# A change to a kernel

A Trainium2 kernel in raw Bass. Each change is traced through the code before it is run; then its result is given, and at the end why.

## The inputs

From the reference program:

~~~python
D_MODEL = 1024
BATCH = 1
SEQ = 1024
DEPTH = 2
DEC_BATCH = 8
DEC_SEQ = 1
PAST_LEN = 4096
PAGE_SIZE = 128
N_MIXERS = 2
N_CONV_LAYERS = (DEPTH + 1) // 2
N_ATTN_LAYERS = DEPTH // 2
CONV_WIDTH = 3
N_HEADS = 8
QK_NOPE_DIM = 128
QK_ROPE_DIM = 64
V_HEAD_DIM = 128
Q_LORA_RANK = 384
KV_LORA_RANK = 256
D_FF = 2816
ROPE_THETA = 10000.0
RMS_EPS = 1e-6
Q_BLOCK = 128
N_MOD = 6
ATTN_SCALE = (QK_NOPE_DIM + QK_ROPE_DIM) ** -0.5
kernel_name = 'hybrid_shortconv_mla_convffn_step'
~~~

The reference program's inputs, by name, type and shape:

~~~text
x_prompt: float32 [1, 1024, 1024]
x_sample: float32 [8, 1, 1024]
cache_kv_latent: float32 [1, 320, 128, 256]
cache_k_rope: float32 [1, 320, 128, 64]
state_mixconv: float32 [1, 8, 2, 1024]
state_ffnconv: float32 [2, 8, 2, 2816]
page_table: int32 [8, 32]
c_prompt: float32 [1, 1024]
c_sample: float32 [8, 1024]
mod_w: float32 [2, 1024, 6144]
mod_b: float32 [2, 6144]
norm_mix_pre: float32 [2, 1024]
norm_mix_post: float32 [2, 1024]
norm_ffn_pre: float32 [2, 1024]
norm_ffn_post: float32 [2, 1024]
sc_w_in: float32 [1, 1024, 3072]
sc_conv_w: float32 [1, 3, 1024]
sc_w_out: float32 [1, 1024, 1024]
mla_w_qa: float32 [1, 1024, 384]
mla_qa_norm: float32 [1, 384]
mla_w_qb: float32 [1, 384, 1536]
mla_w_kva: float32 [1, 1024, 320]
mla_kv_norm: float32 [1, 256]
mla_w_kvb: float32 [1, 256, 2048]
mla_w_o: float32 [1, 1024, 1024]
ffn_w_in: float32 [2, 1024, 5632]
ffn_conv_w: float32 [2, 3, 2816]
ffn_conv_b: float32 [2, 2816]
ffn_w_out: float32 [2, 2816, 1024]
~~~

## The kernel

This version passes the check below. Parts that the changes do not touch are left out, as marked.

~~~python
from contextlib import ExitStack, contextmanager
import numpy as np
import concourse.bass as bass
from concourse import mybir
F32 = mybir.dt.float32
F32R = mybir.dt.float32r
BF16 = mybir.dt.bfloat16
I32 = mybir.dt.int32
ALU = mybir.AluOpType
ACT = mybir.ActivationFunctionType
AX = mybir.AxisListType
P = 128
D = 1024
KD = D // P
TP = 1024
NS = 8
T = TP + NS
KT_TOK = TP // P
F = 2816
KF = F // P
UC, NU = T // 3, 3
DC, ND = T // 4, 4
PL = TP - (ND - 1) * DC
H = 8
DN, DR, DV = 128, 64, 128
QR, KR = 384, 256
KQ, KC = QR // P, KR // P
# ... lines 28 to 37 left out
class Tally:
    def __init__(self, n=0):
        self.n, self.loops = n, []
    def __call__(self, more=0):
        value = self.n + more
        for i, per in self.loops:
            value = i * per + value
        return value
    def add(self, k=1):
        self.n += k
def wait(eng, sem, value):
    if isinstance(value, int) and value <= 0:
        return
    eng.wait_ge(sem, value)
@contextmanager
def loop(eng, trips, per):
    entry = {t: t.n for t in per}
    with eng.Fori(0, trips) as i:
        for t, k in per.items():
            t.loops.append((i, k))
        yield i
    for t, k in per.items():
        assert t.n - entry[t] == k, (t.n - entry[t], k)
        t.n += (trips - 1) * k
        t.loops.pop()
def build(nc, ins, outs):
    (x_prompt, x_sample, cache_lat, cache_pe, state_mix, state_ffn, page_table, c_prompt, c_sample, mod_w, mod_b,
# ... lines 65 to 71 stand in the diff
    def arena(size):
        at = room[0]
        room[0] += (size + 31) // 32 * 32
        return at
    names = set()
    def at(name, shape, off, dt=F32):
        assert name not in names
        names.add(name)
        return nc.alloc_sbuf_tensor_at(name, shape, dt, offset=off, align_bytes=8)
    T4, D4 = T * 4, DC * 4
    A_X = arena(KD * T4)
    A_H = arena(2 * KD * T4)
# ... lines 84 to 90 stand in the diff
    h_hi = at("h_hi", [P, KD, T], A_H, F32R)
    h_lo = at("h_lo", [P, KD, T], A_H + KD * T4, F32R)
    WB = KD * P * 4
    w_raw = [at(f"w_raw{s}", [P, KD, P], A_W + s * WB) for s in range(3)]
    w_hi = [at(f"w_hi{s}", [P, KD, P], A_W + (3 + s) * WB, F32R) for s in range(3)]
# ... lines 96 to 102 stand in the diff
    def small(name, shape, dt=F32):
        n = int(np.prod(shape[1:])) * (2 if dt == BF16 else 4)
        off = c0[0]
# ... lines 106 to 125 left out
    off = A_A
    xs_in = at("xs_in", [NS, D], off); off += D * 4
    c_in = at("c_in", [MLANES, D], off); off += D * 4
# ... lines 129 to 135 stand in the diff
    off = A_A
# ... lines 137 to 152 stand in the diff
    qn_lo = at("qn_lo", [P, KQ, T], off, F32R); off += KQ * T4
    latn = at("latn", [P, KC, T], off); off += KC * T4
# ... lines 155 to 163 left out
    rsm = at("rsm", [P, T], A_O + KQ * T4)
# ... lines 165 to 171 stand in the diff
    qpes = at("qpes", [DR, NS, H], off); off += 256
    lats = at("lats", [P, KC, NS], off); off += KC * 32
# ... lines 174 to 183 stand in the diff
    kT = [at(f"kT{i}", [P, 3, 512], off + i * 6144) for i in range(2)]; off += 2 * 6144
# ... lines 185 to 191 stand in the diff
        ps = ctx.enter_context(nc.psum_tensor("ps", [P, 8, 512], F32))
        def bank(b):
            return ps[:, b, :]
        def upset(s):
            return ps[:, 3 * s:3 * s + NU, 0:UC]
        def chunked(ap):
            return ap.rearrange("p (c n) -> p c n", c=NU)
        def sem(name):
            return ctx.enter_context(nc.semaphore(name))
# ... lines 201 to 208 left out
        raw_ready = [sem(f"raw_ready{s}") for s in range(3)]
        hi_ready = [sem(f"hi_ready{s}") for s in range(3)]
        w_ready = [sem(f"w_ready{s}") for s in range(3)]
# ... lines 212 to 220 stand in the diff
        dve_step, act_step = sem("dve_step"), sem("act_step")
        tab_in, kvb_in = sem("tab_in"), sem("kvb_in")
        qn_r, lat_r, kpe_r = sem("qn_r"), sem("lat_r"), sem("kpe_r")
        qn_t = sem("qn_t")
        tok_t, tok_e, tok_out = sem("tok_t"), sem("tok_e"), [sem("tok_out0"), sem("tok_out1")]
        qpe_r, qlat_r = sem("qpe_r"), sem("qlat_r")
# ... lines 227 to 232 stand in the diff
        kt_mm, kt_ea, kt_ed, sc_mm = sem("kt_mm"), sem("kt_ea"), sem("kt_ed"), sem("sc_mm")
        ch_pe, ch_dve, ch_act, dpv, olat_r = sem("ch_pe"), sem("ch_dve"), sem("ch_act"), sem("dpv"), sem("olat_r")
        neg_ready, wv_in, ov_mm, ov_e, ov_out = (sem("neg_ready"), sem("wv_in"), sem("ov_mm"), sem("ov_e"),
                                                 sem("ov_out"))
# ... lines 237 to 244 stand in the diff
        @block.sync
        def _(sp):
            raws = [Tally() for _ in range(3)]
            def load(slot, dst, src):
                wait(sp, w_ready[slot], raws[slot]())
                sp.dma_start(dst, src).then_inc(raw_ready[slot], 16)
                raws[slot].add()
# ... lines 252 to 281 left out
            with loop(sp, KD - 1, {raws[0]: 1, raws[1]: 1, raws[2]: 1}) as i:
# ... lines 283 to 302 stand in the diff
                load(m, w_raw[m][:], block_cols(w_kva, m * P))
            src = w_kva.rearrange("(k p) m -> p k m", p=P)
            wait(sp, w_ready[2], raws[2]())
# ... lines 306 to 337 left out
            with loop(sp, NS // 2, {seqs: 2}) as i:
                for u in range(2):
# ... lines 340 to 348 left out
                    with sp.Fori(0, NPG) as j:
# ... lines 350 to 352 left out
                        sp.dma_start(pgr[u][:, bass.ds(j, 1), :],
                                     cache_pe[bass.ds(page, 1)].rearrange("a p c -> p a c")).then_inc(pg_in[u], 16)
            sp.wait_ge(dpv, NS + 2)
            for c in range(KC):
# ... lines 357 to 365 stand in the diff
                    sp.dma_start(y_prompt[t * P:(t + 1) * P, :], y_tok[t % 2][:]).then_inc(y_out[t % 2], 16)
# ... lines 367 to 371 left out
        def _(pool):
# ... lines 373 to 378 left out
            pool.affine_select(out=mask_b[:], in_=mask_b[:], compare_op=ALU.is_ge, fill=NEG, base=0,
# ... lines 380 to 417 stand in the diff
# ... lines 418 to 420 left out
                pool.dma_start(dp, tok[t % 2][0:n, KR:KR + DR]).then_inc(tok_out[t % 2], 16)
            with loop(pool, H, {}) as h:
# ... lines 423 to 440 stand in the diff
            pool.wait_ge(tok_out[1], 16 * 8)
        @block.scalar
        def _(act):
            splits = [Tally() for _ in range(3)]
            raw_n = [Tally() for _ in range(3)]
            pres, steps, roots = Tally(), Tally(), Tally()
            def hi_split(s, k, dmas=1):
                raw_n[s].add(16 * dmas)
                act.wait_ge(raw_ready[s], raw_n[s]())
                wait(act, w_done[s], splits[s]())
                act.activation(w_hi[s][:, 0:k, :], w_raw[s][:, 0:k, :], ACT.Copy).then_inc(hi_ready[s], 1)
                splits[s].add()
            def split_next(blocks):
                for b in blocks:
                    hi_split(*b)
# ... lines 456 to 482 left out
            for d in range(ND):
                if d:
                    act.wait_ge(h_ready, d)
# ... lines 486 to 522 stand in the diff
                        act.wait_ge(x_done, pres(1))
                    evac(0, 2)
                    if prev_cols is not None and not last_norm:
                        pre_squares(prev_cols)
                    tiles(2, 4)
                    evac(2, 4)
                    tiles(4, 6)
                    evac(4, 6)
                    if prev_cols is not None:
                        if last_norm:
                            pres.add()
# ... lines 534 to 556 stand in the diff
                    pres.add()
                else:
                    pre_squares(cols)
# ... lines 560 to 565 stand in the diff
                def body(j, blocks, parity):
                    for s in range(n_slots):
# ... lines 568 to 571 left out
                        if s == 0:
                            wait(act, conv_done, convs())
                            act.activation(chunked(a_sb[:, 2:2 + T]), upset(parity), ACT.Copy
                                           ).then_inc(set_free[parity], 1)
                            convs.add()
                            if ffn_layer is not None:
# ... lines 578 to 588 stand in the diff
                    body(n - 1, nxt, 0)
                else:
# ... lines 591 to 593 left out
                    body(None, own, 0)
# ... lines 595 to 606 stand in the diff
                if m < 3:
                    hi_split(s, KD, 3 if m == 2 else 1)
                dst = q_raw[:, m, :] if m < KQ else l_raw[:, m - KQ, :]
# ... lines 610 to 625 left out
            def head(more):
# ... lines 627 to 660 left out
# ... lines 661 to 667 stand in the diff
# ... lines 668 to 697 left out
# ... lines 698 to 708 stand in the diff
# ... lines 709 to 714 left out
        def _(dve):
# ... lines 716 to 722 stand in the diff
            def settle():
                dve.wait_ge(dve_step, steps())
            def lo_split(s, k, dmas=1):
                dve.wait_ge(hi_ready[s], splits[s](1))
                dve.tensor_tensor(w_lo[s][:, 0:k, :], w_raw[s][:, 0:k, :], w_hi[s][:, 0:k, :].bitcast(F32),
                                  ALU.subtract).then_inc(w_ready[s], 1)
                splits[s].add()
# ... lines 730 to 736 stand in the diff
# ... lines 737 to 829 left out
            dve.sem_inc(x_done, ND)
# ... lines 831 to 857 stand in the diff
                        if nxt_norm is not None:
                            sum_squares(sq[:], rs[:])
# ... lines 860 to 878 stand in the diff
                    sum_squares(sq[:], rs[:])
                    pre_norm(*nxt_norm, cols, True)
            STEP_POST, STEP_PRE = 5, 5
# ... lines 882 to 892 left out
            def tails_out(kt, t0):
                for g in range(-(-kt // 4)):
                    n = min(4, kt - 4 * g)
                    dve.wait_ge(tail_t_done, t0 + g + 1)
# ... lines 897 to 906 stand in the diff
            f0, f1 = Tally(), Tally()
            def mixer(j, parity, own):
# ... lines 909 to 925 left out
                if own:
                    lo_split(2, KD)
# ... lines 928 to 939 stand in the diff
            with loop(dve, KD // 2 - 2, {splits[0]: 2, splits[1]: 2, splits[2]: 2, f0: 3, f1: 3, conv_n: 2,
# ... lines 941 to 943 left out
# ... lines 944 to 955 stand in the diff
                def body(j, own):
                    lo_split(0, KD) if own else dve.wait_ge(w_done[0], splits[0]())
                    f0.add()
                    dve.wait_ge(set_free[0], f0())
                    conv(j, vec[:, 2 + l, :], KF, prev_ffn[:, l])
# ... lines 961 to 984 stand in the diff
            dve.wait_ge(w_done[2], splits[2]())
# ... lines 986 to 1023 left out
            for t in range(KT_TOK + 1):
                n = P if t < KT_TOK else NS
                dve.wait_ge(tok_t, t + 1)
# ... lines 1027 to 1033 stand in the diff
                    lo_split(1, KQ)
# ... lines 1035 to 1054 left out
                def norm(q):
                    u = q % 2
                    dve.wait_ge(e_ready, h8(q + 1))
                    step(dve.reciprocal(st[:, 6 + u, 0:1], st[:, 4 + u, 0:1]))
# ... lines 1059 to 1071 stand in the diff
            dve.wait_ge(sn_mm, 1)
# ... lines 1073 to 1117 left out
            with loop(dve, NS // 2 - 1, {groups: 16, seqs: 12, seqs3: 6, dpvs: 2, acts_n: 2, steps: 2,
                                         vns[0]: 32, vns[1]: 32}) as i:
# ... lines 1120 to 1138 stand in the diff
            pe.sem_inc(mod_mm, 2)
            pe.sem_inc(dpv, 2)
# ... lines 1141 to 1197 left out
            def product(slot, ks, rhs, outs_, first=True, last=True):
                pe.wait_ge(w_ready[slot], uses[slot](1))
                uses[slot].add()
                for o, (hi, lo) in zip(outs_, rhs):
                    for n, k in enumerate(ks):
                        f_, l_ = first and n == 0, last and n == len(ks) - 1
                        pe.matmul(o, w_hi[slot][:, n, :], hi(k), start=f_, stop=False)
                        pe.matmul(o, w_hi[slot][:, n, :], lo(k), start=False, stop=False)
                        ins = pe.matmul(o, w_lo[slot][:, n, :], hi(k), start=False, stop=l_)
                ins.then_inc(w_done[slot], 1)
# ... lines 1208 to 1210 left out
            def up_product(slot, s, kt=KD, hi=None, lo=None):
# ... lines 1212 to 1242 stand in the diff
                if norm_next:
                    stat_chunk()
            evs = Tally()
# ... lines 1246 to 1262 left out
            with loop(pe, KD // 2 - 1, {uses[0]: 2, uses[1]: 2, uses[2]: 2, f[0]: 3, f[1]: 3}):
# ... lines 1264 to 1270 stand in the diff
                    up_product(0, 0)
# ... lines 1272 to 1278 stand in the diff
            pe.wait_ge(set_free[0], f[0]())
# ... lines 1280 to 1349 left out
                def values(half):
                    pe.wait_ge(p_t_e, h8(4 * half + 4))
                    n = 4 * half + 4
                    for k in range(n):
                        c = max(0, k - 4 * half) * P
                        ins = pe.matmul(bank(6 + half)[:, c:512], v_sb[:, k, :], p_t[:, k, c:512], start=k == 0,
                                        stop=k >= 4 * half, skip_group_check=True)
                    ins.then_inc(pv_mm, 1)
# ... lines 1358 to 1434 left out
            for h in range(H):
                for k in range(KC):
# ... lines 1437 to 1447 stand in the diff
                wait(pe, yt_e, n - 3)
# ... lines 1449 to 1460 left out
_SHAPES = [(1, TP, D), (NS, 1, D), (1, 1, TP, KR), (1, 1, TP, DR), (1, NS, 1, KR), (1, NS, 1, DR), (1, 1, 2, D),
# ... lines 1462 to 1468 stand in the diff
    return np.ascontiguousarray(np.concatenate([cos, cos, -sin, sin]).astype(np.float32))
def kernel(**inputs):
# ... lines 1471 to 1484 left out
    for name, shape in _OUTS:
        outs.append(nc.dram_tensor(f"out_{name}", shape, F32, kind="ExternalOutput").ap())
# ... lines 1487 to 1489 left out
~~~

## The check

Each version is built for the chip and then run in the instruction-level simulator with its race detector on. The run must end, and the outputs must be finite and agree with the reference within bounds. A version can fail by a data race, a semaphore race, a deadlock, NaN or inf, wrong values, a read of memory that it has not written, or a refusal by the build. The simulator fills memory that was never written with NaN and refuses most reads of bytes that still belong to an earlier tile.

## Change 1, to the kernel above

~~~diff
--- before.py
+++ after.py
@@ -65,7 +65,7 @@
      n_mix_pre, n_mix_post, n_ffn_pre, n_ffn_post, sc_w_in, sc_conv_w, sc_w_out, w_qa, qa_norm, w_qb, w_kva,
      kv_norm, w_kvb, w_o, ffn_w_in, ffn_conv_w, ffn_conv_b, ffn_w_out, rope_tab) = ins
     (y_prompt, y_sample, lat_p, pe_p, lat_s, pe_s, mix_p, mix_s, ffn_p, ffn_s) = outs
-    mid_d = nc.dram_tensor("mid_d", (F, T), F32).ap()
+    mid_d = nc.dram_tensor("mid_d", (2, F, T), F32).ap()
     snew_d = nc.dram_tensor("snew_d", (NS, NS * H), F32).ap()
     base = (nc.sbuf_base + 63) // 64 * 64
     room = [base]
@@ -84,7 +84,6 @@
     A_W = arena(9 * KD * P * 4)
     A_A = arena(2 * KF * D4)
     A_O = arena(2 * KD * D4)
-    A_S = arena(2 * D4)
     A_C = arena(12 * 1024)
     assert room[0] <= nc.sbuf_usable_end, (room[0], nc.sbuf_usable_end)
     xT = at("xT", [P, KD, T], A_X)
@@ -96,7 +95,6 @@
     w_lo = [at(f"w_lo{s}", [P, KD, P], A_W + (6 + s) * WB, F32R) for s in range(3)]
     act_hi = at("act_hi", [P, KF, DC], A_A, F32R)
     act_lo = at("act_lo", [P, KF, DC], A_A + KF * D4, F32R)
-    stage = [at(f"stage{i}", [P, DC], A_S + i * D4) for i in range(2)]
     o_sb = at("o_sb", [P, KD, DC], A_O)
     sq = at("sq", [P, KD, DC], A_O + KD * D4)
     c0 = [A_C]
@@ -129,7 +127,7 @@
     packs = at("packs", [P, 4, P], off); off += 4 * P * 4
     mix_in = at("mix_in", [2 * NS, D], off); off += D * 4
     ffn_in = at("ffn_in", [2 * NS, 2, F], off); off += 2 * F * 4
-    assert off <= A_S
+    assert off <= A_O
     csil = at("csil", [MLANES, D], A_O)
     csT = at("csT", [P, KD, MLANES], A_O + D * 4)
     ptmp = at("ptmp", [P, KF, NS], A_O + D * 4 + 512)
@@ -137,16 +135,17 @@
     a_sb = at("a_sb", [P, 2 + T], off); off += (2 + T) * 4 + 24
     y_sb = at("y_sb", [P, T], off); off += T4
     g_sb = at("g_sb", [P, T], off); off += T4
+    g_parts = at("g_parts", [P, 2, T], off, F32R); off += 2 * T4
     tail = at("tail", [P, KF, TAIL], off); off += KF * TAIL * 4 + 16
     tail_t = at("tail_t", [TAIL, F], off); off += F * 4
-    assert off <= A_S
+    assert off <= A_O
     off = A_A
     q_raw = at("q_raw", [P, KQ, T], off); off += KQ * T4
     l_raw = at("l_raw", [P, KC, T], off); off += KC * T4
     tab = at("tab", [P, T], off); off += T4
     p_t = at("p_t", [P, KT_TOK, 512], off); off += KT_TOK * 2048
     kvb = at("kvb", [P, KC, DN + DV], off); off += KC * (DN + DV) * 4
-    assert off <= A_S
+    assert off <= A_O
     tok = [at(f"tok{i}", [P, KR + DR], A_A + i * 1280) for i in range(2)]
     off = A_H
     qn_hi = at("qn_hi", [P, KQ, T], off, F32R); off += KQ * T4
@@ -165,7 +164,7 @@
     varm = at("varm", [P, T], A_H + 2 * KQ * T4 + KC * T4 + T4)
     rootm = at("rootm", [P, T], A_H + 2 * KQ * T4 + KC * T4 + 2 * T4)
     off = A_O
-    oh = [at(f"oh{i}", [P, 512], off + i * 2048) for i in range(2)]; off += 4096
+    oh = [at(f"oh{i}", [P, 2, 512], off + i * 4096, F32R) for i in range(2)]; off += 8192
     rope1 = at("rope1", [DR, T], off); off += T4
     st = at("st", [P, 8, 2], off); off += 64
     qlat = at("qlat", [P, KC, NS, H], off); off += KC * 256
@@ -174,10 +173,10 @@
     kpes = at("kpes", [DR, NS], off); off += 32
     sx = at("sx", [NS, NS * H], off); off += 256
     olat = at("olat", [P, KC, H, NS], off); off += KC * 256
-    ovs = at("ovs", [P, H, NS], off); off += 256
+    ovs = at("ovs", [P, 2, H, NS], off, F32R); off += 512
     dm = at("dm", [P, 8 * 6], off); off += 192
     ptab = at("ptab", [1, NS * NPG], off, I32); off += NS * NPG * 4
-    assert off <= A_S
+    assert off <= A_C
     pg = [at(f"pg{i}", [P, NPG, KR], A_H + i * NPG * KR * 4) for i in range(2)]
     off = A_A
     pgr = [at(f"pgr{i}", [P, NPG, DR], off + i * NPG * DR * 4) for i in range(2)]; off += 2 * NPG * DR * 4
@@ -185,7 +184,7 @@
     s_sb = [at(f"s_sb{i}", [P, NPG + 1, H], off + i * 1056) for i in range(2)]; off += 2112
     e_sb = [at(f"e_sb{i}", [P, NPG + 1, H], off + i * 1056) for i in range(2)]; off += 2112
     vnew = [at(f"vnew{i}", [1, KR], off + i * 1024) for i in range(2)]; off += 2048
-    assert off <= A_S
+    assert off <= A_O
     y_tok = [at(f"y_tok{i}", [P, D], A_H + i * D * 4) for i in range(2)]
     wv = at("wv", [P, KC, H, DV], A_A)
     with ExitStack() as ctx:
@@ -212,9 +211,9 @@
         w_done = [sem(f"w_done{s}") for s in range(3)]
         set_free = [sem("set_free0"), sem("set_free1")]
         conv_done, act_done, g_ready, g_out = sem("conv_done"), sem("act_done"), sem("g_ready"), sem("g_out")
+        gh_ready, gl_ready = sem("gh_ready"), sem("gl_ready")
         tail_ready, tail_t_done, tail_e, tail_out = sem("tail_ready"), sem("tail_t_done"), sem("tail_e"), sem("tail_out")
-        st_ready = [sem("st_ready0"), sem("st_ready1")]
-        ah_ready, act_ready = sem("ah_ready"), sem("act_ready")
+        act_in = [sem(f"act_in{n}") for n in range(3)]
         var_ready, root_ready = sem("var_ready"), sem("root_ready")
         sq_ready, ss_ready, stat_ready = sem("sq_ready"), sem("ss_ready"), sem("stat_ready")
         x_done, t_ready, hh_ready, h_ready = sem("x_done"), sem("t_ready"), sem("hh_ready"), sem("h_ready")
@@ -227,6 +226,7 @@
         kv_mm, kv_e = sem("kv_mm"), sem("kv_e")
         s_mm, nm_ready, e_ready, p_ready = sem("s_mm"), sem("nm_ready"), sem("e_ready"), sem("p_ready")
         p_t_mm, p_t_e, pv_mm, pv_e = sem("p_t_mm"), sem("p_t_e"), sem("pv_mm"), sem("pv_e")
+        pv_h, ov_h = sem("pv_h"), sem("ov_h")
         head_out = [sem("head_out0"), sem("head_out1")]
         sn_c, sn_mm, sn_e, sn_out, pt_in = sem("sn_c"), sem("sn_mm"), sem("sn_e"), sem("sn_out"), sem("pt_in")
         pg_in, vn_in = [sem("pg_in0"), sem("pg_in1")], [sem("vn_in0"), sem("vn_in1")]
@@ -237,8 +237,21 @@
         yt_mm, yt_e, y_out = sem("yt_mm"), sem("yt_e"), [sem("y_out0"), sem("y_out1")]
         SETS = 3 * KD // 2 + KF
         NORMS = ND + 4 * ND
-        PARTS8 = [(0, 0, 4), (1, 4, 8)]
-        PARTS22 = [(0, 0, 8), (1, 8, 16), (2, 16, 22)]
+        PARTS8 = [(0, 4), (4, 8)]
+        PARTS22 = [(0, 8), (8, 16), (16, 22)]
+        def down_steps(parts):
+            steps = []
+            for m in range(0, KD, 2):
+                for n, (k0, k1) in enumerate(parts):
+                    for u in range(2):
+                        steps.append((m + u, n, len(steps) % len(parts), k0, k1))
+            return steps
+        def down_counts(parts):
+            return [(s, KD) for s in range(len(parts))]
+        def first_blocks(parts):
+            return [(s, k1 - k0) for _, _, s, k0, k1 in down_steps(parts)[:len(parts)]]
+        DOWN_BANK = [0, 1, 2, 3, 4, 5, 7, 2]
+        DOWN_AGO = [8, 8, 3, 8, 8, 8, 8, 5]
         def block_cols(w, c):
             return w[:, bass.ds(c, P)].rearrange("(k p) m -> p k m", p=P)
         block = ctx.enter_context(nc.Block())
@@ -283,20 +296,30 @@
                 for s, c in ((0, D), (1, 2 * D), (2, 0)):
                     cc = sp.snap(i * P + (c + P))
                     load_block(s, sc_w_in, cc)
-            def loads_down(w, parts):
+            def loads_down(w, parts, guards):
                 src = w.rearrange("(k p) m -> p k m", p=P)
-                with loop(sp, ND, {raws[s]: KD for s, _, _ in parts}):
-                    for m in range(KD):
-                        for s, k0, k1 in parts:
-                            load(s, w_raw[s][:, 0:k1 - k0, :], src[:, k0:k1, m * P:(m + 1) * P])
-            def loads_ffn(l):
+                with loop(sp, ND, {raws[s]: KD for s in range(len(parts))}) as d:
+                    col = sp.snap(d * DC)
+                    for n, (m, part, s, k0, k1) in enumerate(down_steps(parts)):
+                        load(s, w_raw[s][:, 0:k1 - k0, :], src[:, k0:k1, m * P:(m + 1) * P])
+                        if n < 2 * len(parts) and n % 2 == 1:
+                            p = n // 2
+                            k0, k1 = parts[p]
+                            if p == 0:
+                                for g, v in guards:
+                                    sp.wait_ge(g, v)
+                            sp.wait_ge(w_done[s], raws[s](-2))
+                            for z, dst in enumerate((act_hi, act_lo)):
+                                sp.dma_start(dst[:, k0:k1, :].bitcast(F32), mid_d[z, k0 * P:k1 * P, bass.ds(col, DC)].rearrange(
+                                    "(k p) c -> p k c", p=P)).then_inc(act_in[p], 16)
+            def loads_ffn(l, guards):
                 with loop(sp, KF, {raws[0]: 1, raws[1]: 1}) as i:
                     for s in range(2):
                         cc = sp.snap(i * P + s * F)
                         load_block(s, ffn_w_in[l], cc)
-                loads_down(ffn_w_out[l], PARTS22)
-            loads_down(sc_w_out, PARTS8)
-            loads_ffn(0)
+                loads_down(ffn_w_out[l], PARTS22, guards)
+            loads_down(sc_w_out, PARTS8, [(g_out, 16 * KD), (tail_out, 32)])
+            loads_ffn(0, [(g_out, 16 * (KD + KF)), (tail_out, 64)])
             for m in range(KQ):
                 load(m, w_raw[m][:], block_cols(w_qa, m * P))
             for m in range(KC):
@@ -357,9 +380,11 @@
                 sp.dma_start(wv[:, c], w_kvb[c * P:(c + 1) * P, :].rearrange("p (h n) -> p h n", h=H)[:, :, DN:DN + DV]
                              ).then_inc(wv_in, 16)
             sp.wait_ge(ov_e, 1)
-            sp.dma_start(mid_d[0:H * DV, TP:T].rearrange("(h p) b -> p h b", p=P), ovs[:]).then_inc(ov_out, 16)
-            loads_down(w_o, PARTS8)
-            loads_ffn(1)
+            for z in range(2):
+                sp.dma_start(mid_d[z, 0:H * DV, TP:T].rearrange("(h p) b -> p h b", p=P), ovs[:, z].bitcast(F32)
+                             ).then_inc(ov_out, 16)
+            loads_down(w_o, PARTS8, [(head_out[0], 16 * H), (head_out[1], 16 * H), (ov_out, 32)])
+            loads_ffn(1, [(g_out, 16 * (KD + 2 * KF)), (tail_out, 96)])
             for t in range(KT_TOK + 1):
                 sp.wait_ge(yt_e, 2 * (t + 1))
                 if t < KT_TOK:
@@ -380,38 +405,25 @@
                                pattern=[[-1, P]], channel_multiplier=1).then_inc(const_ready, 1)
             pool.wait_ge(const_ready, 4)
             pool.tensor_copy(ident_b[:], ident[:]).then_inc(const_ready, 1)
-            stores, staged, used = Tally(), [Tally(), Tally()], Tally()
+            stores = Tally()
             pool.dma_start(mix_s[:, 0:1, :], state_mix[:, 1:2, :]).then_inc(state_out, 16)
             for l in range(2):
                 pool.dma_start(ffn_s[l, :, 0:1, :], state_ffn[l, :, 1:2, :]).then_inc(state_out, 16)
             def store_g(n):
                 with loop(pool, n, {stores: 1}) as i:
                     r = pool.snap(i * P)
-                    pool.wait_ge(g_ready, stores(1))
-                    pool.dma_start(mid_d[bass.ds(r, P), :], g_sb[:]).then_inc(g_out, 16)
+                    pool.wait_ge(gl_ready, stores(1))
+                    pool.dma_start(mid_d[:, bass.ds(r, P), :].rearrange("z p t -> p z t"), g_parts[:].bitcast(F32)
+                                   ).then_inc(g_out, 16)
                     stores.add()
             def store_tail(f, dst_p, dst_s, n):
                 pool.wait_ge(tail_e, n)
                 pool.dma_start(dst_p, tail_t[0:2, 0:f]).then_inc(tail_out, 16)
                 pool.dma_start(dst_s, tail_t[2:TAIL, 0:f]).then_inc(tail_out, 16)
-            def stage_in(kt):
-                with loop(pool, ND, {used: kt}) as d:
-                    col = pool.snap(d * DC)
-                    with loop(pool, kt // 2, {used: 2}) as i:
-                        for u in range(2):
-                            row = pool.snap(i * (2 * P) + u * P)
-                            pool.wait_ge(act_ready, used(1))
-                            pool.dma_start(stage[u][:], mid_d[bass.ds(row, P), bass.ds(col, DC)]
-                                           ).then_inc(st_ready[u], 16)
-                            used.add()
             store_g(KD)
             store_tail(D, mix_p, mix_s[:, 1, :], 2)
-            pool.wait_ge(g_out, 16 * KD)
-            stage_in(KD)
             store_g(KF)
             store_tail(F, ffn_p[0], ffn_s[0, :, 1, :], 8)
-            pool.wait_ge(g_out, 16 * (KD + KF))
-            stage_in(KF)
             for t in range(KT_TOK + 1):
                 pool.wait_ge(tok_e, t + 1)
                 n = P if t < KT_TOK else NS
@@ -423,18 +435,12 @@
                 r = pool.snap(h * DV)
                 for half in range(2):
                     pool.wait_ge(pv_e, h * 2 + (half + 1))
-                    pool.dma_start(mid_d[bass.ds(r, DV), half * 512:(half + 1) * 512], oh[half][:]
-                                   ).then_inc(head_out[half], 16)
+                    pool.dma_start(mid_d[:, bass.ds(r, DV), half * 512:(half + 1) * 512].rearrange(
+                        "z p t -> p z t"), oh[half][:].bitcast(F32)).then_inc(head_out[half], 16)
             pool.wait_ge(sn_e, 1)
             pool.dma_start(snew_d, sx[:]).then_inc(sn_out, 16)
-            for half in range(2):
-                pool.wait_ge(head_out[half], 16 * H)
-            pool.wait_ge(ov_out, 16)
-            stage_in(KD)
             store_g(KF)
             store_tail(F, ffn_p[1], ffn_s[1, :, 1, :], 14)
-            pool.wait_ge(g_out, 16 * (KD + 2 * KF))
-            stage_in(KF)
             pool.wait_ge(tail_out, 16 * 6)
             pool.wait_ge(state_out, 16 * 3)
             pool.wait_ge(tok_out[0], 16 * 10)
@@ -486,37 +492,27 @@
                 pre_squares(slice(d * DC, (d + 1) * DC))
                 square_root()
                 pre_round(slice(d * DC, (d + 1) * DC))
-            def round_act(k):
-                u = k % 2
-                sts[u].add(16)
-                act.wait_ge(st_ready[u], sts[u]())
-                act.activation(act_hi[:, k, :], stage[u][:], ACT.Copy).then_inc(ah_ready, 1)
-            sts = [Tally(), Tally()]
-            def down(kt, parts, nxt, last_norm, tails):
-                own = [(s, k1 - k0) for s, k0, k1 in parts]
-                wait(act, tail_out, 32 * tails)
-                for k in range(kt):
-                    round_act(k)
-                def tiles(m0, m1, nxt_blocks=None, more_acts=False):
-                    for m in range(m0, m1):
-                        last = m == KD - 1
-                        for (s, k0, k1), b in zip(parts, own):
-                            if last:
-                                wait(act, w_done[s], splits[s]())
-                            if not (last and nxt_blocks is not None):
-                                hi_split(*b)
-                            if last and more_acts:
-                                for k in range(k0, k1):
-                                    round_act(k)
-                        if last and nxt_blocks is not None:
-                            split_next(nxt_blocks)
+            def down(parts, nxt, last_norm):
+                order, ahead = down_steps(parts), len(parts)
+                def tiles(m0, m1, nxt_blocks=None):
+                    for n, (m, _, s, _, _) in enumerate(order):
+                        if m0 <= m < m1:
+                            if n + ahead >= len(order) and nxt_blocks is not None:
+                                continue
+                            _, _, s, k0, k1 = order[(n + ahead) % len(order)]
+                            hi_split(s, k1 - k0)
+                    if m1 == KD and nxt_blocks is not None:
+                        split_next(nxt_blocks)
                 def evac(m0, m1):
                     for m in range(m0, m1):
-                        act.wait_ge(w_done[parts[-1][0]], done())
-                        done.add()
-                        act.activation(o_sb[:, m, :], bank(m % 6)[:, 0:DC], ACT.Copy).then_inc(act_step, 1)
+                        s = [s for m_, _, s, _, _ in order if m_ == m][-1]
+                        act.wait_ge(w_done[s], done[s](m // 2 * 2 + 2))
+                        act.activation(o_sb[:, m, :], bank(DOWN_BANK[m])[:, 0:DC], ACT.Copy).then_inc(act_step, 1)
                         steps.add()
-                def chunk(more, prev_cols, nxt_blocks=None):
+                        if m == KD - 1:
+                            for t in done.values():
+                                t.add(KD)
+                def chunk(prev_cols, nxt_blocks=None):
                     tiles(0, 2)
                     if prev_cols is not None:
                         square_root()
@@ -534,23 +530,22 @@
                         else:
                             square_root()
                             pre_round(prev_cols)
-                    tiles(6, 8, nxt_blocks, more)
+                    tiles(6, 8, nxt_blocks)
                     evac(6, 8)
                     if prev_cols is not None and not last_norm:
                         act.wait_ge(h_ready, pres())
                     post_squares()
-                done = Tally(splits[parts[-1][0]].n)
-                S = {splits[s]: KD for s, _, _ in parts}
-                S.update({raw_n[s]: 16 * KD for s, _, _ in parts})
+                done = {s: Tally(splits[s].n - 1) for s in range(len(parts))}
+                per = {splits[s]: KD for s in done}
+                per.update({raw_n[s]: 16 * KD for s in done})
+                per.update({t: KD for t in done.values()})
                 act.preload_act_table(ACT.Sqrt)
-                chunk(True, None)
-                per = dict(S)
-                per.update({done: KD, steps: KD, sts[0]: 16 * kt // 2, sts[1]: 16 * kt // 2, pres: 1,
-                            roots: 1 if last_norm else 2})
+                chunk(None)
+                per.update({steps: KD, pres: 1, roots: 1 if last_norm else 2})
                 with loop(act, ND - 2, per) as i:
                     c = act.snap(i * DC)
-                    chunk(True, bass.ds(c, DC))
-                chunk(False, slice((ND - 2) * DC, (ND - 1) * DC), nxt)
+                    chunk(bass.ds(c, DC))
+                chunk(slice((ND - 2) * DC, (ND - 1) * DC), nxt)
                 cols = slice((ND - 1) * DC, T)
                 square_root()
                 if last_norm:
@@ -560,6 +555,7 @@
                     square_root()
                     pre_round(cols)
             conv_base = [0]
+            gs, g_n = Tally(), Tally()
             def up_run(n, n_slots, ffn_layer, nxt):
                 own = [(s, KD) for s in range(n_slots)]
                 convs = Tally(conv_base[0])
@@ -578,11 +574,16 @@
                                 act.wait_ge(conv_done, convs())
                                 act.activation(y_sb[:], y_sb[:], ACT.Silu,
                                                bias=v_cb[:, bass.ds(j + ffn_layer * KF, 1)]).then_inc(act_done, 1)
+                    gs.add()
+                    act.wait_ge(g_ready, gs())
+                    wait(act, g_out, g_n())
+                    g_n.add(16)
+                    act.activation(g_parts[:, 0, :], g_sb[:], ACT.Copy).then_inc(gh_ready, 1)
                     if blocks is not own:
                         split_next(blocks)
                 per = {splits[s]: 1 for s in range(n_slots)}
                 per.update({raw_n[s]: 16 for s in range(n_slots)})
-                per[convs] = 1
+                per.update({convs: 1, gs: 1, g_n: 16})
                 if n_slots == 2:
                     with loop(act, n - 1, per) as i:
                         body(i, own, 0)
@@ -595,12 +596,12 @@
                     body(None, nxt, 1)
                 conv_base[0] = convs.n
             split_next([(0, KD), (1, KD), (2, KD)])
-            P8, P22 = [(s, k1 - k0) for s, k0, k1 in PARTS8], [(s, k1 - k0) for s, k0, k1 in PARTS22]
+            P8, P22 = first_blocks(PARTS8), first_blocks(PARTS22)
             up_run(KD, 3, None, P8)
-            down(KD, PARTS8, [(0, KD), (1, KD)], False, 1)
+            down(PARTS8, [(0, KD), (1, KD)], False)
             act.preload_act_table(ACT.Silu)
             up_run(KF, 2, 0, P22)
-            down(KF, PARTS22, [(0, KD), (1, KD), (2, KD)], False, 2)
+            down(PARTS22, [(0, KD), (1, KD), (2, KD)], False)
             for m in range(KQ + KC):
                 s = m % 3
                 act.wait_ge(w_done[s], splits[s]())
@@ -661,7 +662,7 @@
                 def evac_o(half):
                     act.wait_ge(pv_mm, h2(half + 1))
                     wait(act, head_out[half], h16())
-                    act.activation(oh[half][:], bank(6 + half), ACT.Copy).then_inc(pv_e, 1)
+                    act.activation(oh[half][:, 0, :], bank(6 + half), ACT.Copy).then_inc(pv_h, 1)
                 exp(0)
                 for q in range(1, KT_TOK):
                     exp(q)
@@ -698,11 +699,14 @@
             with loop(act, NS // 2 - 1, {groups: 16, seqs: 12}):
                 decode_seq(0)
                 decode_seq(1)
+            act.wait_ge(ov_mm, 1)
+            act.activation(ovs[:, 0], bank(0)[:, 0:H * NS].rearrange("p (h b) -> p h b", h=H), ACT.Copy
+                           ).then_inc(ov_h, 1)
             split_next(P8)
-            down(KD, PARTS8, [(0, KD), (1, KD)], False, 0)
+            down(PARTS8, [(0, KD), (1, KD)], False)
             act.preload_act_table(ACT.Silu)
             up_run(KF, 2, 1, P22)
-            down(KF, PARTS22, [], True, 3)
+            down(PARTS22, [], True)
             for n in range(2 * (KT_TOK + 1)):
                 t, half = n // 2, n % 2
                 w = P if t < KT_TOK else NS
@@ -716,7 +720,6 @@
             steps = Tally()
             splits = [Tally() for _ in range(3)]
             stats, pres = Tally(), Tally()
-            spl_act = Tally(2)
             def step(ins):
                 ins.then_inc(dve_step, 1)
                 steps.add()
@@ -730,7 +733,6 @@
             def split_next(blocks):
                 for b in blocks:
                     lo_split(*b)
-            dve.sem_inc(act_ready, 2)
             dve.wait_ge(setup_t, 1)
             for t, r in enumerate((125, 108, 66, 66)):
                 step(dve.tensor_copy(vec[:, t, 0:r], bank(0)[:, t * P:t * P + r]))
@@ -831,27 +833,18 @@
             for d in range(ND):
                 sum_squares(sq[:], rs[:])
                 pre_norm(0, 0, slice(d * DC, (d + 1) * DC), d == ND - 1)
-            def low_act(k):
-                dve.wait_ge(ah_ready, spl_act(-1))
-                dve.tensor_tensor(act_lo[:, k, :], stage[k % 2][:], act_hi[:, k, :].bitcast(F32), ALU.subtract
-                                  ).then_inc(act_ready, 1)
-                spl_act.add()
-            def down(kt, parts, nxt, norm, nxt_norm):
-                own = [(s, k1 - k0) for s, k0, k1 in parts]
-                for k in range(kt):
-                    low_act(k)
-                def tiles(m0, m1, nxt_blocks=None, more_acts=False):
-                    for m in range(m0, m1):
-                        last = m == KD - 1
-                        for (s, k0, k1), b in zip(parts, own):
-                            if not (last and nxt_blocks is not None):
-                                lo_split(*b)
-                            if last and more_acts:
-                                for k in range(k0, k1):
-                                    low_act(k)
-                        if last and nxt_blocks is not None:
-                            split_next(nxt_blocks)
-                def chunk(more, prev, nxt_blocks=None):
+            def down(parts, nxt, norm, nxt_norm):
+                order, ahead = down_steps(parts), len(parts)
+                def tiles(m0, m1, nxt_blocks=None):
+                    for n, (m, _, s, _, _) in enumerate(order):
+                        if m0 <= m < m1:
+                            if n + ahead >= len(order) and nxt_blocks is not None:
+                                continue
+                            _, _, s, k0, k1 = order[(n + ahead) % len(order)]
+                            lo_split(s, k1 - k0)
+                    if m1 == KD and nxt_blocks is not None:
+                        split_next(nxt_blocks)
+                def chunk(prev, nxt_blocks=None):
                     tiles(0, 2)
                     if prev is not None:
                         post_norm(*norm, prev, False)
@@ -860,19 +853,18 @@
                     tiles(2, 6)
                     if prev is not None and nxt_norm is not None:
                         pre_norm(*nxt_norm, prev, False)
-                    tiles(6, 8, nxt_blocks, more)
+                    tiles(6, 8, nxt_blocks)
                     sum_squares(sq[:], rs[:])
                 per_norm = 1 if nxt_norm is None else 2
-                chunk(True, None)
-                n0 = steps.n
-                per = {splits[s]: KD for s, _, _ in parts}
-                per.update({spl_act: kt, stats: per_norm, steps: STEP_POST + (per_norm - 1) * STEP_PRE})
+                chunk(None)
+                per = {splits[s]: KD for s in range(len(parts))}
+                per.update({stats: per_norm, steps: STEP_POST + (per_norm - 1) * STEP_PRE})
                 if nxt_norm is not None:
                     per[pres] = 1
                 with loop(dve, ND - 2, per) as i:
                     c = dve.snap(i * DC)
-                    chunk(True, bass.ds(c, DC))
-                chunk(False, slice((ND - 2) * DC, (ND - 1) * DC), nxt)
+                    chunk(bass.ds(c, DC))
+                chunk(slice((ND - 2) * DC, (ND - 1) * DC), nxt)
                 cols = slice((ND - 1) * DC, T)
                 post_norm(*norm, cols, True)
                 if nxt_norm is not None:
@@ -897,10 +889,16 @@
                     dve.tensor_copy(tail_t[:, g * 4 * P:(g * 4 + n) * P], bank(6 + g % 2)[0:TAIL, 0:n * P]
                                     ).then_inc(tail_e, 1)
             conv_n, g_n, set0 = Tally(), Tally(), Tally()
-            def gate_out(src, parity):
+            def gate(parity):
+                dve.tensor_tensor(chunked(g_sb[:]), chunked(y_sb[:]), upset(parity), ALU.mult).then_inc(g_ready, 1)
+                gs.add()
+                dve.wait_ge(g_ready, gs())
+                dve.sem_inc(set_free[parity], 1)
                 wait(dve, g_out, g_n())
                 g_n.add(16)
-                dve.tensor_tensor(chunked(g_sb[:]), chunked(y_sb[:]), upset(parity), ALU.mult)
+                dve.wait_ge(gh_ready, gs())
+                dve.tensor_tensor(g_parts[:, 1, :], g_sb[:], g_parts[:, 0, :].bitcast(F32), ALU.subtract
+                                  ).then_inc(gl_ready, 1)
             split_next([(0, KD), (1, KD), (2, KD)])
             step(dve.memset(a_sb[:, 0:2], 0.0))
             settle()
@@ -928,12 +926,7 @@
                 else:
                     dve.wait_ge(w_done[2], splits[2]())
                 f[parity].add()
-                wait(dve, g_out, g_n())
-                g_n.add(16)
-                dve.tensor_tensor(chunked(g_sb[:]), chunked(y_sb[:]), upset(parity), ALU.mult).then_inc(g_ready, 1)
-                gs.add()
-                dve.wait_ge(g_ready, gs())
-                dve.sem_inc(set_free[parity], 1)
+                gate(parity)
             gs = Tally()
             mixer(0, 0, True)
             mixer(1, 1, True)
@@ -944,12 +937,12 @@
                 mixer(j + 3, 1, True)
             mixer(KD - 2, 0, True)
             mixer(KD - 1, 1, False)
-            P8, P22 = [(s, k1 - k0) for s, k0, k1 in PARTS8], [(s, k1 - k0) for s, k0, k1 in PARTS22]
-            split_next(P8)
+            P8, P22 = first_blocks(PARTS8), first_blocks(PARTS22)
             settle()
             dve.sem_inc(tail_ready, 1)
             tails_out(KD, 0)
-            down(KD, PARTS8, [(0, KD), (1, KD)], (0, 0), (0, 1))
+            split_next(P8)
+            down(PARTS8, [(0, KD), (1, KD)], (0, 0), (0, 1))
             def ffn(l, nxt, t0):
                 step(dve.memset(a_sb[:, 0:2], 0.0))
                 settle()
@@ -961,24 +954,19 @@
                     lo_split(1, KD) if own else dve.wait_ge(w_done[1], splits[1]())
                     silus.add()
                     dve.wait_ge(act_done, silus())
-                    dve.wait_ge(g_out, g_n())
-                    g_n.add(16)
                     f1.add()
-                    dve.tensor_tensor(chunked(g_sb[:]), chunked(y_sb[:]), upset(1), ALU.mult).then_inc(g_ready, 1)
-                    gs.add()
-                    dve.wait_ge(g_ready, gs())
-                    dve.sem_inc(set_free[1], 1)
+                    gate(1)
                 with loop(dve, KF - 1, {splits[0]: 1, splits[1]: 1, f0: 1, f1: 1, silus: 1, g_n: 16, gs: 1,
                                         steps: 4}) as i:
                     body(i, True)
                 body(KF - 1, False)
-                split_next(nxt)
                 settle()
                 dve.sem_inc(tail_ready, 1)
                 tails_out(KF, t0)
+                split_next(nxt)
             silus = Tally()
             ffn(0, P22, 2)
-            down(KF, PARTS22, [(0, KD), (1, KD), (2, KD)], (0, 1), (1, 0))
+            down(PARTS22, [(0, KD), (1, KD), (2, KD)], (0, 1), (1, 0))
             lo_split(0, KD)
             lo_split(1, KD)
             lo_split(2, KD)
@@ -1027,7 +1015,7 @@
                 if t >= 2:
                     dve.wait_ge(tok_out[t % 2], 32 * (t // 2))
                 dve.tensor_copy(tok[t % 2][0:n, :], bank(6 + t % 2)[0:n, 0:KR + DR]).then_inc(tok_e, 1)
-            h1, h4, h8 = Tally(), Tally(), Tally()
+            h2, h4, h8 = Tally(), Tally(), Tally()
             def head(h, more):
                 if more:
                     lo_split(0, KQ)
@@ -1059,13 +1047,21 @@
                     settle()
                     dve.tensor_scalar(p_sb[u][:, 0:(q + 1) * P], p_sb[u][:, 0:(q + 1) * P], st[:, 6 + u, 0:1], None,
                                       ALU.mult).then_inc(p_ready, 1)
+                def low_out(half):
+                    dve.wait_ge(pv_h, h2(half + 1))
+                    dve.tensor_tensor(oh[half][:, 1, :], bank(6 + half), oh[half][:, 0, :].bitcast(F32), ALU.subtract
+                                      ).then_inc(pv_e, 1)
                 top(0)
                 for q in range(1, KT_TOK):
                     top(q)
                     norm(q - 1)
+                    if q == 6:
+                        low_out(0)
                 norm(KT_TOK - 1)
+                low_out(1)
                 h8.add(8)
-            with loop(dve, H - 1, {splits[0]: 1, splits[1]: 1, h4: 4, h8: 8, steps: 20}) as h:
+                h2.add(2)
+            with loop(dve, H - 1, {splits[0]: 1, splits[1]: 1, h2: 2, h4: 4, h8: 8, steps: 20}) as h:
                 head(h, True)
             head(H - 1, False)
             settle()
@@ -1120,19 +1116,20 @@
                 b = dve.snap(i * 2)
                 decode_seq(b + 2, 0)
                 decode_seq(b + 3, 1)
-            dve.wait_ge(ov_mm, 1)
-            dve.tensor_copy(ovs[:], bank(0)[:, 0:H * NS].rearrange("p (h b) -> p h b", h=H)).then_inc(ov_e, 1)
+            dve.wait_ge(ov_h, 1)
+            dve.tensor_tensor(ovs[:, 1], bank(0)[:, 0:H * NS].rearrange("p (h b) -> p h b", h=H),
+                              ovs[:, 0].bitcast(F32), ALU.subtract).then_inc(ov_e, 1)
             split_next(P8)
-            down(KD, PARTS8, [(0, KD), (1, KD)], (1, 0), (1, 1))
+            down(PARTS8, [(0, KD), (1, KD)], (1, 0), (1, 1))
             f0.add(KQ + H)
             f1.add(KQ)
             ffn(1, P22, 8)
-            down(KF, PARTS22, [], (1, 1), None)
+            down(PARTS22, [], (1, 1), None)
         @block.tensor
         def _(pe):
             uses = [Tally() for _ in range(3)]
             f = [Tally(), Tally()]
-            stats, acts_b = Tally(), Tally(2)
+            stats, acts = Tally(), [Tally() for _ in range(3)]
             def trans(out, in_):
                 r = in_.shape[0]
                 return pe.transpose(out, in_, ident[0:r, 0:r])
@@ -1212,31 +1209,33 @@
                 wait(pe, set_free[s], f[s]())
                 f[s].add()
                 product(slot, range(kt), wide(hi or h_hi, lo or h_lo), [upset(s)[:, c, :] for c in range(NU)])
-            def down(kt, parts, norm_next):
-                def tile(m, first_chunk_tile):
-                    ago = 2 if m < 2 else 6 if m >= 6 else KD
-                    wait(pe, act_step, evs(1 - ago))
-                    evs.add()
-                    for n, (s, k0, k1) in enumerate(parts):
-                        if first_chunk_tile:
-                            pe.wait_ge(act_ready, acts_b(k1))
-                        product(s, range(k0, k1), [(lambda k: act_hi[:, k, :], lambda k: act_lo[:, k, :])],
-                                [bank(m % 6)[:, 0:DC]], n == 0, n == len(parts) - 1)
+            def down(parts, norm_next, tail_tiles=0):
+                def pair(m, start):
+                    for u in range(2):
+                        wait(pe, act_step, evs(1 + u - DOWN_AGO[m + u]))
+                    evs.add(2)
+                    if m == 6 and tail_tiles:
+                        pe.wait_ge(tail_e, tail_tiles)
+                    for m_, n, s, k0, k1 in down_steps(parts):
+                        if m_ // 2 == m // 2:
+                            if start and m_ == m:
+                                acts[n].add(32)
+                                pe.wait_ge(act_in[n], acts[n]())
+                            product(s, range(k0, k1), [(lambda k: act_hi[:, k, :], lambda k: act_lo[:, k, :])],
+                                    [bank(DOWN_BANK[m_])[:, 0:DC]], n == 0, n == len(parts) - 1)
                 def chunk(prev):
-                    tile(0, True)
-                    acts_b.add(kt)
-                    tile(1, False)
+                    pair(0, True)
                     if prev:
                         stat_chunk()
-                    for m in range(2, 4):
-                        tile(m, False)
+                    pair(2, False)
                     if prev and norm_next:
                         stat_chunk()
-                    for m in range(4, 8):
-                        tile(m, False)
+                    pair(4, False)
+                    pair(6, False)
                 chunk(False)
-                per = {uses[s]: KD for s, _, _ in parts}
-                per.update({evs: KD, acts_b: kt, stats: 2 if norm_next else 1})
+                per = {uses[s]: KD for s in range(len(parts))}
+                per.update({acts[n]: 32 for n in range(len(parts))})
+                per.update({evs: KD, stats: 2 if norm_next else 1})
                 with loop(pe, ND - 1, per):
                     chunk(True)
                 stat_chunk()
@@ -1264,7 +1263,7 @@
                 triple(0)
                 triple(1)
             tails(KD, 1)
-            down(KD, PARTS8, True)
+            down(PARTS8, True, te[0])
             def ffn(n):
                 pe.wait_ge(h_ready, n)
                 with loop(pe, KF, {uses[0]: 1, uses[1]: 1, f[0]: 1, f[1]: 1}):
@@ -1272,7 +1271,7 @@
                     up_product(1, 1)
             ffn(2 * ND)
             tails(KF, 2)
-            down(KF, PARTS22, True)
+            down(PARTS22, True, te[0])
             pe.wait_ge(h_ready, 3 * ND)
             for m in range(KQ + KC + 1):
                 up_product(m % 3, m % 2)
@@ -1437,11 +1436,11 @@
                     ins = pe.matmul(bank(0)[:, h * NS:(h + 1) * NS], wv[:, k, h, :], olat[:, k, h, :],
                                     start=k == 0, stop=k == KC - 1)
             ins.then_inc(ov_mm, 1)
-            down(KD, PARTS8, True)
+            down(PARTS8, True)
             f[0].add(H)
             ffn(4 * ND)
             tails(KF, 3)
-            down(KF, PARTS22, False)
+            down(PARTS22, False, te[0])
             pe.wait_ge(x_done, 5 * ND)
             for n in range(2 * (KT_TOK + 1)):
                 t, half = n // 2, n % 2
@@ -1462,7 +1461,7 @@
            (1, NS, 2, D), (2, 1, 2, F), (2, NS, 2, F)]
 def rope_table():
     half = DR // 2
-    inv = np.float32(10000.0) ** (-np.arange(half, dtype=np.float32) * np.float32(2.0) / np.float32(DR))
+    inv = (10000.0 ** (-np.arange(half) * 2.0 / DR)).astype(np.float32)
     pos = np.concatenate([np.arange(TP), np.full(NS, PAST)]).astype(np.float32)
     ang = (inv[:, None] * pos[None, :]).astype(np.float32)
     cos, sin = np.cos(ang), np.sin(ang)
~~~

### Trace

**1. Diff in order.**
- `mid_d` becomes (2,F,T). The arena `A_S` and `stage` go; bounds become `A_O` or `A_C`.
- `g_parts` is new. `oh` and `ovs` gain a hi/lo axis.
- New semaphores `gh_ready`, `gl_ready`, `act_in[3]`, `pv_h`, `ov_h`; `st_ready`, `ah_ready`, `act_ready` go.
- `down_steps` orders weight blocks in tile pairs; `DOWN_BANK` and `DOWN_AGO` place tiles in PSUM.
- SP loads `act_hi`/`act_lo` itself, behind `guards`. Pool loses `stage_in`.
- ACT and DVE split g, the heads and `ovs` before the store; `down` is rewritten on ACT, DVE and PE. `split_next` moves behind `tails_out`.
- `rope_table` computes its powers in float64.

**2. Space.** D4 = 258·4 = 1032, T4 = 4128.
- A_A is 2·22·1032 = 45408 bytes. Up phase: 4160+4128+4128+8256+896+11264 = 32832, taking TAIL as 10 from the `tail_t` slices. Attention: 12384+8256+4128+16384+2048 = 43200, which fits.
- A_O is 16512. From `oh`: 8192+4128+64+512+256+64+32+256+512+512+192+1024 = 15744 (with 32 pages per sequence), 768 below the limit.
- `rsm` covers A_O+12384..16512, so `qlat`, `lats` and `ptab` now lie on it. `ptab` formerly sat at 11648..12672, already partly on it, so its load was already ordered after part of that region. The writers of `lats` and `kpes` are in lines left out.

**3. Does the slot order agree among SP, ACT, DVE and PE?** For `PARTS22`, pair (0,1) gives (0,n0,s0), (1,n0,s1), (0,n1,s2), (1,n1,s0), (0,n2,s1), (1,n2,s2). Each slot serves 2 blocks per pair and 8 per chunk, matching `{raws[s]: KD}`. Step n prefetches n+3 in the same slot, and `hi_split` waits `w_done[s]` for step n. The last 3 of the last chunk are skipped in favour of `nxt_blocks`. `PARTS8` alternates slots 0,1, again 8 each. `raw_n` gains 16·8 per chunk, as `per` says.

**4. Does `evac` wait for the right product?** `done[s]` starts at `splits[s].n - 1`, the products before this phase. Tile 0 ends at the second use of slot 1 (`PARTS22`): wait base+2. Tile 7 ends at slot 2's eighth use: 7//2·2+2 = 8. In `PARTS8` tile 0 ends on slot 0's second use, again base+2. All `done` tallies advance by 8 only after m=7. The counts are exact.

**5. Can an `act_hi` load overwrite a part still being read?** The line is `sp.wait_ge(w_done[s], raws[s](-2))`. Let base be the loads before the chunk.
- `PARTS22`, n=1: slot 1, value base−1. The previous chunk's last slot-1 use is (6,n2), the one before (7,n0), so part 0 is finished.
- n=3: slot 0, value base, whose last use is (7,n1). n=5: slot 2, base, (7,n2).
- `PARTS8`: n=1 gives base−1 on slot 1, which is (7,n0); n=3 gives base, (7,n1).

TensorE matmuls complete in program order, as the Trainium skill states under TensorE, so the earlier tile's reads are complete too. On the reading side, PE does `acts[n].add(32)`; two DMAs of 16 meet exactly 32, then 64, 96, 128. No partial count is used.

**6. First chunk, over the up-phase buffers.** Guards are `g_out` ≥ 128 and `tail_out` ≥ 32 for the convolution, then 16·30 and 64, then 16·52 and 96. `g_out` follows `gl_ready`, hence both reads of `g_sb` and the last `upset` read. `tail_out` covers `tail_t`. For `w_o`, `sp.wait_ge(ov_e, 1)` precedes everything, and `ov_out` is two DMAs, 32. Banks 0 to 5 are therefore free when PE passes `act_in[0]`.

**7. Do the guards block something they wait for?** With P22, the guard at n=1 precedes the load of step 2, yet ACT's `split_next(P22)` wants slot 2. ACT reaches that only after the last `gh_ready`. `tail_out` needs DVE, PE and Pool; DVE runs `tails_out` before `split_next(nxt)` now, so it is not held by `hi_ready[2]`. Under the old order it would have been; the move closes the cycle.

**8. PSUM placement.** Banks are 0,1,2,3,4,5,7,2. Tile 7 reuses bank 2 with ago 5, which is tile 2 of the same chunk; the next tile 2 has ago 3, which is tile 7 before it. `pair` waits `evs(1+u-ago)`, exact for both. ACT evacuates tiles 2,3 before `tiles(4,6)`, so `pair(6)` can proceed. Within a pair the two open groups lie in different banks, so `first_mm` of one cannot clear the other's bits. Bank 7 also serves tails: `tail_e` is waited, and `tail_out` already implies it. The bank of `stat_chunk` and the definition of `te` are in lines left out.

**9. The g path.** Trip 0: DVE writes `g_sb` (`g_ready` 1), ACT writes half 0 (`gh_ready` 1), DVE half 1 (`gl_ready` 1), Pool stores. Trip 1: DVE rewrites `g_sb` without `g_out`; is its reader finished? ACT's read was awaited through `gh_ready`. DVE's own subtract has conv steps behind it, and the `settle()` on them, ahead of the next write of `g_sb`, covers it. ACT waits `g_out` ≥ 16 before half 0, DVE before half 1. Last FFN trip 21: the counts continue, `g_n: 16, gs: 1`. ACT's wait ends its body, after the `hi_split`s DVE needs, so there is no cycle.

**10. Heads.** ACT waits `head_out`, writes half 0 and raises `pv_h`; DVE `low_out` waits `h2(half+1)`, reads the bank after ACT, and raises `pv_e`. The store therefore follows both writes. `low_out(0)` follows `top(6)` and `norm(5)`; a cycle would need `evac_o(0)` to lie after `exp(7)` on ACT. That line is left out. `h2` adds 2 per head, as the loop declares. `ovs` uses the same order, `ov_h` then `ov_e`.

**11. Legality.** Loads and stores bitcast F32R to F32, so the HWDGE copy does not cast; the Trainium skill ties casts to SWDGE, float32r destinations included. Bytes in `mid_d` were rounded by ACT and DVE writes into F32R tensors. Whether a builder check wants the rounded writer directly before an F32R matmul, the Trainium skill does not say. `low_out` has one PSUM input, which VectorE allows.

**12. DRAM reuse and rope.** Each phase's `mid_d` stores depend on the previous `down`, whose loads PE has awaited. The rope change alters last bits of the powers `inv` only.

**13. Weighing.** No fault is established by the printed lines. The riskiest new access is SP overwriting `act_hi` between chunks; `sp.wait_ge(w_done[s], raws[s](-2))` closes it. The residual risks are the unseen position of `evac_o(0)` and F32R operands arriving by DMA. The forecast is a pass.

Verdict before the run: it passes the check (chance of passing: 76 in 100).

### Result

The version passed the check.

## Why change 1 passed

A near version deadlocked:

~~~text
DeadlockException: Deadlock detected!
simulate(): machine quiescent with 41 timeline(s) still parked — deadlock:
  core 0 I-1566: parked on SemWait { wait: SyncWait { sync_type: semaphore, id: 119, ant_name: Some("raw_ready2"), wait_mode: sem_ge_imm, wait_value: Some(144), wait_reg: None }, receive_overhead_ns: 4 }
  core 0 I-368: parked on SemWait { wait: SyncWait { sync_type: semaphore, id: 140, ant_name: Some("tail_out"), wait_mode: sem_ge_imm, wait_value: Some(64), wait_reg: None }, receive_overhead_ns: 0 }
[cut]
~~~

From that version to this one:

~~~diff
--- before.py
+++ after.py
@@ -939,8 +939,8 @@
             mixer(KD - 1, 1, False)
             P8, P22 = first_blocks(PARTS8), first_blocks(PARTS22)
-            split_next(P8)
             settle()
             dve.sem_inc(tail_ready, 1)
             tails_out(KD, 0)
+            split_next(P8)
             down(PARTS8, [(0, KD), (1, KD)], (0, 0), (0, 1))
             def ffn(l, nxt, t0):
@@ -961,8 +961,8 @@
                     body(i, True)
                 body(KF - 1, False)
-                split_next(nxt)
                 settle()
                 dve.sem_inc(tail_ready, 1)
                 tails_out(KF, t0)
+                split_next(nxt)
             silus = Tally()
             ffn(0, P22, 2)
~~~

The likeliest break is a cycle between the weight loads and the guards in `loads_down`. In the first FFN, SP loads steps 0 and 1, then waits on the guards (`tail_out` 64), and only then loads step 2, the first `PARTS22` block of slot 2. The `tail_out` stores need DVE's `tails_out(KF, t0)`. DVE now runs it before `split_next(nxt)`, whose third block waits on `hi_ready[2]` and so on ACT, which waits on that load.

The near version had `split_next(nxt)` first. Its message shows `raw_ready2` at 144 parked: nine loads of 16, eight of them from the convolution up phase and the ninth this block. It also shows `tail_out` at 64 parked, likely ACT's `hi_split` and SP's guard. The rest follows from the code: DVE held at `hi_ready[2]`, so `tail_ready` was not raised for the FFN.

`split_next(P8)` after the convolution could not cycle: both its blocks, slots 0 and 1, load before the guard. The message agrees, naming 64 and not 32. The rule comes from the code's order and the message.

Between chunks, `sp.wait_ge(w_done[s], raws[s](-2))` keeps `act_hi` intact, and the counts hold on recount.

On a chip. No chip run of this version is shown, and a pass in the simulator leaves that open.

The trace in hindsight. The forecast was right, and step 7 decided it: it found the cycle of the near version and the move that removes it. Step 2 is false in "formerly sat at 11648..12672, already partly on it": the old offsets sum to 10368, so `ptab` lay at 10368..11392, clear of `rsm`, which starts at 12384. Its new place, 14720..15744, lies wholly on `rsm`, so that argument for the load's order falls; the ordering line is not printed, and only the clean race detector settles it for this run. The other recounted numbers, 15744 and 768 among them, hold. Step 10 rested on the unseen `evac_o(0)` and step 11 on unknown F32R rules; the pass settles both for the checker.

To carry over. When loads move onto an in-order queue behind guards, list the blocks loaded after the guard and check that no engine waits for one of them before doing the work that the guard needs. When a buffer grows, recompute old and new offsets of everything behind it before claiming that an overlap was already there.
